# A change to a kernel

A Trainium2 kernel in Tile. Each change is traced through the code before it is run; then its result is given, and at the end why.

## The inputs

From the reference program:

~~~python
D_MODEL = 1024
BATCH = 1
SEQ = 256
DEPTH = 2
N_A = DEPTH // 2
N_B = DEPTH - N_A
N_HEADS = 8
HEAD_DIM = D_MODEL // (2 * N_HEADS)
V_DIM = 2 * HEAD_DIM
CONV_WIDTH = 3
N_GROUPS = 4
EXPERTS_PER_GROUP = 4
N_EXPERTS = N_GROUPS * EXPERTS_PER_GROUP
TOP_K = 2
D_EXPERT = D_MODEL // 2
Q_BLOCK = 128
EPS = 1e-6
NEG_INF = -1e30
kernel_name = "yoco_shortconv_diffattn_hmoe_adaln"
_drawn_inputs = setup_inputs
def setup_inputs(seed: int = 0) -> dict:
    key = jax.random.key(seed)
    ks = iter(jax.random.split(key, 40))
    D = D_MODEL
    f32 = jnp.float32
    def nrm(shape, s):
        return jax.random.normal(next(ks), shape, f32) * s
    return {
        "x": nrm((BATCH, SEQ, D), 1.0),
        "c": nrm((BATCH, D), 1.0),
        "mod_w": nrm((DEPTH, D, 6 * D), 0.5 * D ** -0.5),
        "mod_b": nrm((DEPTH, 6 * D), 0.02),
        "norm_mix_g": 1.0 + nrm((DEPTH, D), 0.02),
        "norm_ffn_g": 1.0 + nrm((DEPTH, D), 0.02),
        "conv_in_w": nrm((N_A, D, 3 * D), D ** -0.5),
        "conv_w": nrm((N_A, CONV_WIDTH, D), CONV_WIDTH ** -0.5),
        "conv_b": nrm((N_A, D), 0.02),
        "conv_out_w": nrm((N_A, D, D), D ** -0.5),
        "kv_mod_w": nrm((D, 2 * D), 0.5 * D ** -0.5),
        "kv_mod_b": nrm((2 * D,), 0.02),
        "kv_norm_g": 1.0 + nrm((D,), 0.02),
        "kv_w": nrm((D, 2 * D), D ** -0.5),
        "q_w": nrm((N_B, D, D), D ** -0.5),
        "lam_q1": nrm((N_B, HEAD_DIM), 0.1),
        "lam_k1": nrm((N_B, HEAD_DIM), 0.1),
        "lam_q2": nrm((N_B, HEAD_DIM), 0.1),
        "lam_k2": nrm((N_B, HEAD_DIM), 0.1),
        "subln_g": 1.0 + nrm((N_B, V_DIM), 0.02),
        "o_w": nrm((N_B, D, D), D ** -0.5),
        "router_group_w": nrm((DEPTH, D, N_GROUPS), D ** -0.5),
        "router_group_b": nrm((DEPTH, N_GROUPS), 0.01),
        "router_exp_w": nrm((DEPTH, D, N_EXPERTS), D ** -0.5),
        "router_exp_b": nrm((DEPTH, N_EXPERTS), 0.01),
        "exp_w1": nrm((DEPTH, N_EXPERTS, D, D_EXPERT), D ** -0.5),
        "exp_w3": nrm((DEPTH, N_EXPERTS, D, D_EXPERT), D ** -0.5),
        "exp_w2": nrm((DEPTH, N_EXPERTS, D_EXPERT, D), D_EXPERT ** -0.5),
        "final_norm_g": 1.0 + nrm((D,), 0.02),
    }
def setup_inputs(seed=0):
    import zlib
    import numpy as np
    out = dict(_drawn_inputs(seed))
    spreads = {}
    factors = {'norm_mix_g': 3.212,
     'norm_ffn_g': 3.769,
     'conv_b': 6.073,
     'kv_mod_b': 5.704,
     'kv_norm_g': 8.0,
     'lam_q1': 4.506,
     'lam_k1': 5.762,
     'lam_q2': 4.751,
     'lam_k2': 8.0,
     'subln_g': 7.807,
     'router_group_b': 6.49,
     'router_exp_b': 7.587,
     'final_norm_g': 2.743}
    for name, (base, spread) in spreads.items():
        noise = np.random.default_rng([zlib.crc32(name.encode()), seed]).standard_normal(out[name].shape)
        drawn = base * np.exp(spread * noise) if base else spread * noise
        out[name] = __import__('jax').numpy.asarray(drawn.astype(out[name].dtype))
    for name, factor in factors.items():
        out[name] = (out[name] * factor).astype(out[name].dtype)
    return out
~~~

## The kernel

This version passes the check below. Parts that the changes do not touch are left out, as marked.

~~~python
import math
from contextlib import ExitStack
import concourse.bass as bass
import concourse.tile as tile
from concourse import mybir
from concourse._compat import with_exitstack
from concourse.masks import make_identity
F32 = mybir.dt.float32
FR = mybir.dt.float32r
BF16 = mybir.dt.bfloat16
I32 = mybir.dt.int32
ALU = mybir.AluOpType
AF = mybir.ActivationFunctionType
AX = mybir.AxisListType
PSUM = bass.MemoryType.PSUM
D = 1024
S = 256
K = 8
NH = 8
NE = 16
CAP = 64
EPS = 1e-6
LAMBDA_INIT = 0.8 - 0.6 * math.exp(-0.3)
NW = 14
NT = 11
LA = 3
OV = 3, 6
TICK = 2
NG = 4
@with_exitstack
def tile_yoco_trunk(ctx: ExitStack, tc: tile.TileContext,
                    x, c, mod_w, mod_b, norm_mix_g, norm_ffn_g, conv_in_w, conv_w, conv_b,
                    conv_out_w, kv_mod_w, kv_mod_b, kv_norm_g, kv_w, q_w, lam_q1, lam_k1,
                    lam_q2, lam_k2, subln_g, o_w, router_group_w, router_group_b,
                    router_exp_w, router_exp_b, exp_w1, exp_w3, exp_w2, final_norm_g, out):
    nc = tc.nc
    PE, V, A, G = nc.tensor, nc.vector, nc.scalar, nc.gpsimd
    const = ctx.enter_context(tc.tile_pool(name="const", bufs=1))
    wp = ctx.enter_context(tc.tile_pool(name="wp", bufs=NW))
    bigp = ctx.enter_context(tc.tile_pool(name="bigp", bufs=5))
    rowp = ctx.enter_context(tc.tile_pool(name="rowp", bufs=2))
    p2k = ctx.enter_context(tc.tile_pool(name="p2k", bufs=NT))
    p1 = ctx.enter_context(tc.tile_pool(name="p1", bufs=1))
    sm = ctx.enter_context(tc.tile_pool(name="sm", bufs=1))
    acc = ctx.enter_context(tc.tile_pool(name="acc", bufs=8, space=PSUM))
    ctx.enter_context(tc.manual_schedule())
    def ps(name):
        return acc.tile([128, 512], F32, name=name, tag="acc")
    def hi_part(hi, a):
        A.activation(hi, a, AF.Copy)
    def lo_part(eng, lo, a, hi):
        eng.tensor_tensor(lo, a, hi.bitcast(F32), op=ALU.subtract)
    def t2k(name, dt=F32, n=512):
        return p2k.tile([128, n], dt, name=name, tag="t2k")
    def pk(w):
        return w.rearrange("(p k) f -> p k f", p=128)
    def kp(w):
        return w.rearrange("(k p) f -> p k f", p=128)
    def half(h):
        return slice(512 * h, 512 * h + 512)
    stream = []
    def add(*ks, n=2):
        for i in range(n):
            for key, src in ks:
                m = src.shape[1] // n
                stream.append((key, i * m, src[:, i * m:i * m + m]))
    def mod_chunk(l, v, h):
        add((("mod", l, v, h), pk(mod_w[l][:, half(2 * v + h)])))
    def pair(l, n, last=False):
        es = (2 * n, 2 * n + 1)
        add(*((("w1", l, e), pk(exp_w1[l, e])) for e in es))
        add(*((("w3", l, e), pk(exp_w3[l, e])) for e in es), n=4 if last else 2)
        if last:
            for h in range(2):
                add(*((("w2", l, e, h), pk(exp_w2[l, e])[:, :, half(h)]) for e in es), n=2 + 2 * h)
        else:
            add(*((("w2", l, e), pk(exp_w2[l, e])) for e in es))
    for v in range(2):
        for h in range(2):
            mod_chunk(0, v, h)
    CIN = [(blk, j) for j in range(2) for blk in "cvb"]
    for i, (blk, j) in enumerate(CIN):
        s0 = 2 * "bcv".index(blk) + j
        add((("cin", blk, j), pk(conv_in_w[0][:, half(s0)])))
        mod_chunk(0, 2 + i // 2, i % 2)
    for h in range(2):
        add((("cout", h), kp(conv_out_w[0][:, half(h)])))
        mod_chunk(0, 5, h)
    for v in range(2):
        for h in range(2):
            add((("kvm", v, h), pk(kv_mod_w[:, half(2 * v + h)])))
    for n in range(8):
        pair(0, n)
    for h in range(4):
        add((("kv", h), pk(kv_w[:, half(h)])))
        if h < 2:
            mod_chunk(1, 0, h)
            if h == 1:
                mod_chunk(1, 1, 0)
        else:
            mod_chunk(1, (1, 2)[h - 2], (1, 0)[h - 2])
    for h, vs in enumerate((((2, 1),), ((3, 0), (3, 1)))):
        add((("q", h), pk(q_w[0][:, half(h)])))
        for v in vs:
            mod_chunk(1, *v)
    add(*((("o", h), kp(o_w[0][:, half(h)])) for h in range(2)))
    mod_chunk(1, 4, 0)
    mod_chunk(1, 4, 1)
    mod_chunk(1, 5, 0)
    mod_chunk(1, 5, 1)
    for n in range(8):
        pair(1, n, n == 7)
    where, size, tiles = {}, {}, {}
    for i, (key, k0, src) in enumerate(stream):
        where[key, k0] = i
        size[key] = src.shape[1]
    nxt = [0]
    part = [None, 2048]
    def upto(n):
        while nxt[0] < min(n, len(stream)):
            key, k0, src = stream[nxt[0]]
            kn, fn = src.shape[1:]
            if kn * fn < 2048:
                if part[1] == 2048:
                    part[:] = [wp.tile([128, 2048], F32, name="w"), 0]
                w = part[0][:, part[1]:part[1] + kn * fn].rearrange("p (n f) -> p n f", n=kn)
                part[1] += kn * fn
            else:
                w = wp.tile([128, kn, fn], F32, name="w")
            nc.sync.dma_start(w, src)
            tiles[key, k0] = w
            nxt[0] += 1
    def W(key, k, n=1):
        k0 = k - k % size[key]
        upto(where[key, k0] + 1)
        w = tiles[key, k0]
        return w[:, k - k0, :] if n == 1 else w[:, k - k0:k - k0 + n, :]
    prepared, order = {}, []
    def prepare(n):
        while len(prepared) < min(n, len(order)):
            kk = order[len(prepared)]
            w = W(*kk)
            hi, lo = t2k("whi", FR), t2k("wlo", FR)
            hi_part(hi, w)
            lo_part(V if kk[1] % 4 == 1 and kk[0] not in (("q", 1), ("o", 0), ("o", 1)) else G, lo, w, hi)
            prepared[kk] = hi, lo
    def parts(key, k):
        prepare(order.index((key, k)) + LA)
        return prepared[key, k]
    class Proj:
        def __init__(self, key, xh, xl, across, name):
            self.key, self.xh, self.xl, self.across = key, xh, xl, across
            self.p = [ps(name), ps(name)]
            if across:
                for p in self.p:
                    PE.matmul(p, lhsT=zero.to_broadcast([128, 128]), rhs=zero.to_broadcast([128, 512]),
                              start=True, stop=False)
        def step(self, k, tts=(0, 1)):
            wh, wl = parts(self.key, k)
            xh, xl = self.xh(k), self.xl(k)
            for i, (w, x) in enumerate(((wh, xh), (wh, xl), (wl, xh))):
                first, last = k + i == 0, k + i == K + 1
                if self.across:
                    for b in range(4):
                        PE.matmul(self.p[b // 2][:, 256 * (b % 2):256 * (b % 2) + 256],
                                  lhsT=w[:, 128 * b:128 * b + 128], rhs=x,
                                  start=False, stop=last and b % 2 == 1)
                else:
                    for tt in tts:
                        PE.matmul(self.p[tt], lhsT=x[:, 128 * tt:128 * tt + 128], rhs=w,
                                  start=first, stop=last)
    xs = const.tile([128, 2, D], F32, name="xs")
    for tt in range(2):
        nc.sync.dma_start(xs[:, tt], x[0, 128 * tt:128 * tt + 128, :])
    R = const.tile([42, 512], F32, name="R")
    rows = (
        (40, c, "o (r f) -> (o r) f"),
        (0, mod_b, "l (r f) -> (l r) f"),
        (24, kv_mod_b, "(r f) -> r f"),
        (28, norm_mix_g, "l (r f) -> (l r) f"),
        (32, norm_ffn_g, "l (r f) -> (l r) f"),
        (36, kv_norm_g, "(r f) -> r f"),
        (38, final_norm_g, "(r f) -> r f"),
    )
    for r, src, pat in rows:
        a = src.rearrange(pat, f=512)
        A.dma_start(R[r:r + a.shape[0], :], a)
    ident = const.tile([128, 128], F32, name="ident")
    make_identity(nc, ident)
    neghalf = const.tile([128, 16], F32, name="neghalf")
    G.memset(neghalf, -0.5)
    sel4 = const.tile([128, 1], F32, name="sel4")
    G.memset(sel4, 0.0)
    for j in range(4):
        G.memset(sel4[32 * j:32 * j + 1], 1.0)
    zero = const.tile([128, 1], BF16, name="zero")
    G.memset(zero, 0.0)
    ones = const.tile([128, 128], F32, name="ones")
    G.memset(ones, 1.0)
    iot = const.tile([128, 128], F32, name="iot")
    G.iota(iot, pattern=[[1, 128]], base=0, channel_multiplier=0,
           allow_small_or_imprecise_dtypes=True)
    tri = const.tile([128, 128], F32, name="tri")
# ... lines 204 to 206 left out
    low4 = const.tile([128, 4, 4], F32, name="low4")
# ... lines 208 to 210 left out
    tmp = bigp.tile([128, 2048], F32, name="tmp", tag="big")
# ... lines 212 to 219 left out
    rb = const.tile([128, 2, 20], F32, name="rb")
# ... lines 221 to 232 left out
    Rc = const.tile([128, K, 21], F32, name="Rc")
    V.tensor_copy(Rc, pcol[:, 0:21 * K].rearrange("p (k v) -> p k v", k=K))
    cact = const.tile([128, K], F32, name="cact")
    A.activation(cact, Rc[:, :, 20], AF.Silu)
    rw = const.tile([128, 2, K, 32], F32, name="rw")
# ... lines 238 to 241 left out
    def gemv_pe(key):
        p = ps("pg")
        for i in range(2):
            for j in range(4):
                PE.matmul(p[32 * j:32 * j + 32], lhsT=cact[:, 4 * i + j:4 * i + j + 1].to_broadcast([128, 32]), rhs=W(key, 4 * i + j),
                          start=i == 0, stop=i == 1)
        g = t2k("gsb")
        A.activation(g, p, AF.Copy)
        return g, sel4
    def gemv_v(key):
        g = t2k("gsb")
        def op(k):
            if k == 0:
                V.tensor_scalar(g, W(key, 0), cact[:, 0:1], None, op0=ALU.mult)
            else:
                V.scalar_tensor_tensor(g, W(key, k), cact[:, k:k + 1], g, op0=ALU.mult, op1=ALU.add)
        def add_bias(r):
            V.scalar_tensor_tensor(g[0:42], R, ident[0:42, r:r + 1], g[0:42], op0=ALU.mult, op1=ALU.add)
        return g, ones[:, 0:1], op, add_bias
    waiting, running, ready = [], [], []
    def step(n):
        for _ in range(n):
            if not running:
                if not waiting:
                    return
                t = waiting.pop(0)
                g, o, op, add_bias = gemv_v(t.next_key())
                ops = [lambda k=k, op=op: op(k) for k in range(K)]
                if isinstance(t, Row):
                    ops.append(lambda r=t.bias(len(t.part)), f=add_bias: f(r))
                running.extend([t, (g, o), ops])
            t, part, ops = running
            ops.pop(0)()
            if not ops:
                t.part.append(part)
                ready.append([t, 0])
                running.clear()
    def finish(age=0):
        while ready and ready[0][1] >= age:
            ready.pop(0)[0].finish()
    def tick(n):
        step(n)
        for t in ready:
            t[1] += 1
        finish(3)
    class Cols:
        def __init__(self, keys):
            self.keys, self.pc = list(keys), None
            self.part = []
        def next_key(self):
            return self.keys[len(self.part)]
        def finish(self):
            if self.pc is None:
                self.pc = sm.tile([128, K], F32, name="pcs", bufs=4)
                self.h = 0
            g, s = self.part[self.h]
            p = ps("pc")
            rng = slice(64 * self.h, 64 * self.h + 64)
            for k in range(K):
                PE.matmul(p[rng, k:k + 1], lhsT=g[:, k::8], rhs=s, start=True, stop=True)
            V.tensor_copy(self.pc[rng], p[rng, 0:K])
            self.h += 1
    class Row:
        def __init__(self, l, v):
            self.l, self.v = l, v
            self.row = rowp.tile([128, D], F32, name="row")
            self.part, self.h = [], 0
        def next_key(self):
            return "mod", self.l, self.v, len(self.part)
        def bias(self, h):
            return 12 * self.l + 2 * self.v + h
        def finish(self):
            g, s = self.part[self.h]
            p = ps("pr")
            if s is sel4:
                row_bias(p, self.bias(self.h), start=True, stop=False)
            PE.matmul(p, lhsT=s.to_broadcast([128, 128]), rhs=g, start=s is not sel4, stop=True)
            A.activation(self.row[:, half(self.h)], p, AF.Copy)
            self.h += 1
    def pe_start(task):
        task.part.append(gemv_pe(task.next_key()))
    def at_once(task):
        pe_start(task)
        task.finish()
    def mod_cols(l, v):
        return Cols([("mod", l, v, h) for h in range(2)])
    def shift_scale(prefix, csh, csc, v, gidx):
        sh = const.tile([128, K], F32, name=prefix + "sh")
        V.tensor_add(sh, csh.pc, Rc[:, :, v])
        gsc = const.tile([128, K], F32, name=prefix + "gs")
        V.scalar_tensor_tensor(gsc, csc.pc, 1.0, Rc[:, :, v + 1], op0=ALU.add, op1=ALU.add)
        V.tensor_mul(gsc, gsc, Rc[:, :, gidx])
        return sh, gsc
    def row_bias(p, r, **kw):
        PE.matmul(p, lhsT=ident[0:42, r:r + 1].to_broadcast([42, 128]), rhs=R, **kw)
    class Norm:
        def __init__(self):
            self.ss = sm.tile([128, 2, 2], F32, name="ss", bufs=2)
        def square(self, tt, h):
            A.activation(t2k("sq"), xs[:, tt, half(h)], AF.Square, accum_out=self.ss[:, tt, h:h + 1])
        def rstd(self):
            ms = sm.tile([128, 2], F32, name="ms", bufs=2)
            V.tensor_add(ms, self.ss[:, :, 0], self.ss[:, :, 1])
            V.tensor_scalar(ms, ms, 1.0 / D, EPS, op0=ALU.mult, op1=ALU.add)
            rstd = sm.tile([128, 2], F32, name="rstd", bufs=2)
            G.tensor_tensor(rstd, ms, neghalf[:, 0:2], op=ALU.pow)
            return rstd
        def apply(self):
            rstd = self.rstd()
            xn = bigp.tile([128, 2, D], F32, name="xn", tag="big")
            V.tensor_scalar(xn[:, 0], xs[:, 0], rstd[:, 0:1], None, op0=ALU.mult)
            A.activation(xn[:, 1], xs[:, 1], AF.Copy, scale=rstd[:, 1:2])
            return xn
    def transposed(xn, k2):
        p = ps("ph")
        for kk in range(2):
            for tt in range(2):
                PE.transpose(p[:, 256 * kk + 128 * tt:256 * kk + 128 * tt + 128],
                             xn[:, tt, 2 * k2 + kk::8], ident)
        return p
    def pairs(p):
        return p.rearrange("p (k t) -> p k t", k=2)
    def modulate(h, mod, k, on_v, src=None):
        sh, gsc = mod
        src = h if src is None else src
        if on_v:
            V.tensor_scalar(h, src, gsc[:, k:k + 1], sh[:, k:k + 1], op0=ALU.mult, op1=ALU.add)
        else:
            A.activation(h, src, AF.Identity, scale=gsc[:, k:k + 1], bias=sh[:, k:k + 1])
    def split(xh, xl, x, eng):
        hi_part(xh, x)
        lo_part(eng, xl, x, xh)
    def route(l, hT, fill):
# ... lines 375 to 379 left out
        lq = p2k.tile([128, S], F32, name="lq", tag="t2k")
# ... lines 381 to 385 left out
        lg = sm.tile([128, 2, 20], F32, name="lg")
# ... lines 387 to 392 left out
        ahead = p1.tile(b4, F32, name="ahead", tag="ohc", bufs=4)
        tie = p1.tile(b4, F32, name="tie", tag="ohc", bufs=4)
# ... lines 395 to 398 left out
        rank = sm.tile([128, 2, 20], F32, name="rank")
        V.tensor_reduce(rank.rearrange("p t (g e) -> p (t g) e", e=4), ahead, axis=AX.X, op=ALU.add)
        ohg = sm.tile([128, 2, 4], F32, name="ohg")
        V.tensor_scalar(ohg, rank[:, :, 0:4], 1.0, None, op0=ALU.is_lt)
        sel = sm.tile([128, 3, NE], F32, name="sel")
# ... lines 404 to 413 left out
        m5 = sm.tile([128, 10, 1], F32, name="m5")
        V.tensor_reduce(m5, r4, axis=AX.X, op=ALU.max)
        ex = sm.tile([128, 2, 20], F32, name="ex")
# ... lines 417 to 421 left out
        posm = sm.tile([128, 2, NE], F32, name="posm")
# ... lines 423 to 426 left out
        def weights():
            V.scalar_tensor_tensor(ex[:, :, 4:20], rank[:, :, 4:20], 2.0, ex[:, :, 4:20],
                                   op0=ALU.is_lt, op1=ALU.mult)
            den = sm.tile([128, 2, 5], F32, name="den")
# ... lines 431 to 434 left out
            comb = sm.tile([128, 2, NE], F32, name="comb")
# ... lines 436 to 441 left out
    def most(tot):
        pp = ps("pp")
        PE.matmul(pp[:, 0:16], lhsT=ones, rhs=tot, start=True, stop=True)
        cnt = sm.tile([128, 1], F32, name="cnt")
        V.tensor_reduce(cnt, pp[:, 0:16], axis=AX.X, op=ALU.max)
        cnti = sm.tile([128, 1], I32, name="cnti")
        V.tensor_copy(cnti, cnt)
        return cnti
    class Gather:
        def __init__(self, m, xhl, posm, comb, mod):
            self.m, self.xhl, self.comb, self.mod = m, xhl, comb, mod
            self.oh = p1.tile([128, 2, 4, CAP], FR, name="ohe")
            for tt in range(2):
                V.tensor_tensor(self.oh[:, tt], iot[:, None, 0:CAP].to_broadcast([128, 4, CAP]),
                                posm[:, tt, 4 * m:4 * m + 4][:, :, None].to_broadcast([128, 4, CAP]),
                                op=ALU.is_equal)
            self.xg = bigp.tile([128, K, 4 * CAP], F32, name="xg", tag="big")
# ... lines 459 to 472 left out
        def back(self):
            oh = self.oh.bitcast(F32)
            self.st = p2k.tile([128, 2, S], FR, name="sct", tag="t2k")
            self.cs = sm.tile([128, 2], F32, name="cs", bufs=2)
            p, pc = ps("psc"), ps("pcs")
            for i in range(2):
                o = [oh[:, tt, 2 * i:2 * i + 2].rearrange("p e s -> p (e s)") for tt in range(2)]
                for tt in range(2):
                    PE.transpose(p[:, 256 * i + 128 * tt:256 * i + 128 * tt + 128], o[tt], ident)
                e = 4 * self.m + 2 * i
                for tt in range(2):
                    PE.matmul(pc[:, 2 * i:2 * i + 2], lhsT=o[tt], rhs=self.comb[0][:, tt, e:e + 2],
                              start=tt == 0, stop=tt == 1)
            A.activation(self.st, p.rearrange("p (i t) -> p i t", i=2), AF.Copy)
            for i in range(2):
                r = slice(64 * i, 64 * i + 64)
                A.activation(self.cs[r], pc[r, i:4:2], AF.Copy)
    def moe_up(l, n, xg, nm, mid=None):
        es = (2 * n, 2 * n + 1)
        p = ps("p" + nm)
        for k in range(K):
            for i in range(2):
                c = 64 * (2 * (n % 2) + i)
                PE.matmul(p[64 * i:64 * i + 64], lhsT=xg[:, k, c:c + 64],
                          rhs=W((nm, l, es[i]), k), start=k == 0, stop=k == K - 1)
            if k == 3 and mid is not None:
                mid()
        return p
    def moe_hid(pw1, pw3):
        s = t2k("silu")
        A.activation(s, pw1, AF.Silu)
        V.tensor_mul(s, s, pw3)
        return s
    def moe_hid_T(hid):
        p = ps("pht")
        for k in range(4):
            PE.transpose(p[:, 128 * k:128 * k + 128], hid[:, k::4], ident)
        hT = p2k.tile([128, 4, 128], F32, name="hidT", tag="t2k")
        A.activation(hT, p.rearrange("p (k s) -> p k s", k=4), AF.Copy)
        return hT
    def moe_down(l, n, hT, cs, row, st):
        es = (2 * n, 2 * n + 1)
        ys = []
        py = [ps("py") for _ in range(2)]
        last = l == 1 and n == 7
        for h, k in [(h, k) for h in range(2) for k in range(4)]:
            for i in range(2):
                w = W(("w2", l, es[i], h), k) if last else W(("w2", l, es[i]), k)[:, half(h)]
                PE.matmul(py[h][64 * i:64 * i + 64], lhsT=hT[:, k, 64 * i:64 * i + 64],
                          rhs=w, start=k == 0, stop=k == 3)
            if last and (h, k) == (1, 1):
                moe_scatter(ys, st, then1, (0,))
            if k == 3:
                y = t2k("y")
                V.scalar_tensor_tensor(y, py[h], cs[:, n % 2:n % 2 + 1], row[:, half(h)],
                                       op0=ALU.mult, op1=ALU.mult)
                if n == 7:
                    ys.append((y,))
                else:
                    ys.append((t2k("yh", FR), t2k("yl", FR)))
                    split(*ys[h], y, G)
        return ys, st
    def moe_scatter(ys, st, then=None, hs=(0, 1)):
        for h in hs:
            for tt in range(2):
                p = ps("psx")
                sel = st[:, 128 * tt:128 * tt + 128]
                if len(ys[h]) == 1:
                    PE.matmul(p, lhsT=sel.bitcast(F32), rhs=ys[h][0], start=True, stop=True)
                else:
                    for i, v in enumerate(ys[h]):
                        PE.matmul(p, lhsT=sel, rhs=v, start=i == 0, stop=i == 1)
                V.tensor_add(xs[:, tt, half(h)], xs[:, tt, half(h)], p)
                if then is not None:
                    then(tt, h)
    def moe_overflow(l, xhl, posm, comb, cnti, sh, gsc, row):
        v = nc.values_load(cnti[0:1, 0:1], min_val=0, max_val=S)
        with tc.If(v > CAP):
            with tc.For_i(0, NE, 1) as ei:
                pc = sm.tile([128, 2, 1], F32, name="ovp")
                cc = sm.tile([128, 2, 1], F32, name="ovc")
                V.tensor_copy(pc, posm[:, :, bass.ds(ei, 1)])
                V.tensor_copy(cc, comb[:, :, bass.ds(ei, 1)])
                pb = sm.tile([128, 2, 1], F32, name="ovb")
                oh = p1.tile([128, 2, 128], FR, name="ovo", tag="ohe")
                sc = p1.tile([128, 2, 128], F32, name="ovs", tag="ohc", bufs=4)
                xg = bigp.tile([128, K, 128], F32, name="ovx", tag="big")
                st = p2k.tile([128, S], F32, name="ovst", tag="t2k")
                wt = wp.tile([128, 2 * D], F32, name="w")
                wt2 = wp.tile([128, D], F32, name="w")
                shd = p2k.tile([128, 2, 128], F32, name="ovsl", tag="t2k")
                s, hd = shd[:, 0], shd[:, 1]
                y = t2k("ovy0"), t2k("ovy1")
                for b in range(2):
                    lo = CAP + 128 * b
                    V.tensor_scalar(pb, pc, float(-lo), None, op0=ALU.add)
                    for tt in range(2):
                        V.tensor_scalar(oh[:, tt], iot[:, 0:128], pb[:, tt], None, op0=ALU.is_equal)
                        V.tensor_scalar(sc[:, tt], oh[:, tt].bitcast(F32), cc[:, tt], None, op0=ALU.mult)
                    for k4 in range(2):
                        p = ps("ovg")
                        for kk in range(4):
                            for i, a in enumerate(xhl):
                                for tt in range(2):
                                    PE.matmul(p[:, 128 * kk:128 * kk + 128],
                                              lhsT=a[:, tt, 4 * k4 + kk::8], rhs=oh[:, tt],
                                              start=i + tt == 0, stop=i + tt == 2)
                        for kk in range(4):
                            k = 4 * k4 + kk
                            V.tensor_scalar(xg[:, k], p[:, 128 * kk:128 * kk + 128],
                                            gsc[:, k:k + 1], sh[:, k:k + 1],
                                            op0=ALU.mult, op1=ALU.add)
                    p = ps("ovt")
                    for tt in range(2):
                        PE.transpose(p[:, 128 * tt:128 * tt + 128], sc[:, tt], ident)
                    V.tensor_copy(st, p[:, 0:S])
                    py = [ps("ovy"), ps("ovy")]
                    for fb in range(4):
                        fs = slice(128 * fb, 128 * fb + 128)
                        w1 = wt[:, 0:D].rearrange("p (k f) -> p k f", k=K)
                        w3 = wt[:, D:2 * D].rearrange("p (k f) -> p k f", k=K)
                        w2 = wt2
                        nc.sync.dma_start(w1, exp_w1[l, bass.ds(ei, 1), :, fs].rearrange(
                            "e (p k) f -> p (e k) f", p=128))
                        nc.sync.dma_start(w3, exp_w3[l, bass.ds(ei, 1), :, fs].rearrange(
                            "e (p k) f -> p (e k) f", p=128))
                        nc.sync.dma_start(w2, exp_w2[l, bass.ds(ei, 1), fs, :].rearrange(
                            "e p f -> p (e f)"))
                        p = ps("ovh")
                        for j, w in enumerate((w1, w3)):
                            for k in range(K):
                                PE.matmul(p[:, 128 * j:128 * j + 128], lhsT=w[:, k, :],
                                          rhs=xg[:, k, :], start=k == 0, stop=k == K - 1)
                        A.activation(s, p[:, 0:128], AF.Silu)
                        V.tensor_mul(hd, s, p[:, 128:256])
                        for h in range(2):
                            PE.matmul(py[h], lhsT=hd, rhs=w2[:, half(h)],
                                      start=fb == 0, stop=fb == 3)
                    for h in range(2):
                        V.tensor_mul(y[h], py[h], row[:, half(h)])
                    for h in range(2):
                        for tt in range(2):
                            p = ps("ovsx")
                            PE.matmul(p, lhsT=st[:, 128 * tt:128 * tt + 128], rhs=y[h],
                                      start=True, stop=True)
                            V.tensor_add(xs[:, tt, half(h)], xs[:, tt, half(h)], p)
    def moe(l, norm, sh, gsc, row, fill, then):
        xn = norm.apply()
        fill()
        hT = bigp.tile([128, K, S], F32, name="hT", tag="big")
        for k2 in range(K // 2):
            p = transposed(xn, k2)
            for kk in range(2):
                modulate(hT[:, 2 * k2 + kk], (sh, gsc), 2 * k2 + kk, kk == 0, p[:, 256 * kk:256 * kk + 256])
        xhl = [bigp.tile([128, 2, D], FR, name=n, tag="big") for n in ("xh", "xl")]
        for h in range(2):
            split(*(v[:, :, half(h)] for v in xhl), xn[:, :, half(h)], G)
        posm, comb, tot = route(l, hT, fill)
        comb = [comb]
        gs = {}
        def gather(n, stage):
            if n > 6:
                return
            if stage == 0:
                gs[n] = gs[n + 1] = Gather(n // 2, xhl, posm, comb, (sh, gsc))
            gs[n].part(stage)
        def rest():
            gather(0, 1)
            comb[0] = comb[0]()
        gather(0, 0)
        late = None
        for n in range(8):
            last = l == 1 and n == 7
            if last:
                upto(len(stream))
            g = gs[n]
            pw1 = moe_up(l, n, g.xg, "w1", rest if n == 0 else None)
            if n in (5, 6):
                fill()
            if last and late is not None:
                moe_scatter(*late)
            pw3 = moe_up(l, n, g.xg, "w3")
            hid = moe_hid(pw1, pw3)
            if late is not None and not last:
                moe_scatter(*late)
            if n == 0:
                fill()
                g.back()
            hT = moe_hid_T(hid)
            gather(n - n % 2 + 2, n % 2)
            late = moe_down(l, n, hT, g.cs, row, g.st[:, n % 2])
            if n % 2 and n < 7:
                gs[n + 1].back()
            if n == max(0, OV[l] - 2):
                cnti = most(tot)
            if l == 0 and n == 7:
                prepare(len(prepared) + 3)
            if n == OV[l]:
                moe_scatter(*late)
                late = None
                upto(len(stream) if l else where[("w1", l, 2 * n + 2), 0] + NW - 2)
                moe_overflow(l, xhl, posm, comb[0], cnti, sh, gsc, row)
        moe_scatter(*late, then, (1,) if l == 1 else (0, 1))
    norm = Norm()
    for tt in range(2):
        for h in range(2):
            norm.square(tt, h)
    xn = norm.apply()
    hT = bigp.tile([128, K, S], F32, name="hT", tag="big")
    for k2 in range(K // 2):
        A.activation(hT[:, 2 * k2:2 * k2 + 2], pairs(transposed(xn, k2)), AF.Copy)
    csh, csc = mod_cols(0, 0), mod_cols(0, 1)
    for t in (csh, csc):
        for _ in range(2):
            at_once(t)
    amod = shift_scale("a0", csh, csc, 0, 14)
    hTh, hTl = (bigp.tile([128, K, S], FR, name=n, tag="big") for n in ("hTh", "hTl"))
    for k in range(0, K, 2):
        for kk in (k, k + 1):
            modulate(hT[:, kk], amod, kk, kk % 3 != 2)
        split(hTh[:, k:k + 2], hTl[:, k:k + 2], hT[:, k:k + 2], V)
    lsum = const.tile([128, 2], F32, name="lsum")
    V.tensor_mul(lamv[:, 0:4:2], lamv[:, 0:4:2], lamv[:, 1:4:2])
    V.tensor_reduce(lsum, lamv[:, 0:4:2], axis=AX.X, op=ALU.add)
    pcv = ps("pcv")
    PE.transpose(pcv[:, 0:33], C33, ident[0:33, 0:33])
    cw = const.tile([128, 33], F32, name="cw")
    V.tensor_copy(cw, pcv[:, 0:33])
    rowa = Row(0, 2)
    csh, csc = mod_cols(0, 3), mod_cols(0, 4)
    waiting.extend(t for t in (rowa, csh, csc) for _ in range(2))
    yT = bigp.tile([128, K, S], F32, name="yT", tag="big")
    order.extend((("cin", *c), k) for c in CIN for k in range(K))
    order.extend((("cout", h), k) for h in range(2) for k in range(K))
    yTh, yTl = hTh, hTl
    for i, (blk, j) in enumerate(CIN):
        if blk == "c":
            czs = bigp.tile([128, 2, 4, S], F32, name="czs", tag="big")
            cs, zs = czs[:, 0], czs[:, 1]
        pr = Proj(("cin", blk, j), lambda k: hTh[:, k], lambda k: hTl[:, k], True, "pci")
        for k in range(K):
            pr.step(k)
            tick(1)
            if (blk, j) == ("b", 1) and k in (1, 3):
                split(yTh[:, k - 1:k + 1], yTl[:, k - 1:k + 1], yT[:, k - 1:k + 1], G)
        for b2 in range(2):
            pv = pr.p[b2].rearrange("p (b t) -> p b t", b=2)
            bs = slice(2 * b2, 2 * b2 + 2)
            if blk == "c":
                A.activation(cs[:, bs], pv, AF.Copy)
            elif blk == "v":
                V.tensor_mul(zs[:, bs], pv, cs[:, bs])
                for b in (2 * b2, 2 * b2 + 1):
                    ch = 4 * j + b
                    zc = cs[:, b]
                    V.tensor_scalar(zc, zs[:, b], cw[:, 16 + ch:17 + ch],
                                    cw[:, 24 + ch:25 + ch], op0=ALU.mult, op1=ALU.add)
                    for d in (1, 2):
                        t = 2 - d
                        V.scalar_tensor_tensor(zc[:, d:S], zs[:, b, 0:S - d], cw[:, 8 * t + ch:8 * t + ch + 1],
                                               zc[:, d:S], op0=ALU.mult, op1=ALU.add)
            else:
                V.tensor_mul(yT[:, 4 * j + 2 * b2:4 * j + 2 * b2 + 2], pv, cs[:, bs])
    for k in (4, 6):
        split(yTh[:, k:k + 2], yTl[:, k:k + 2], yT[:, k:k + 2], V)
    def residual(p, row, norm, tt, h):
        t = t2k("t")
        V.tensor_mul(t, p, row.row[:, half(h)])
        (V if h else G).tensor_tensor(xs[:, tt, half(h)], xs[:, tt, half(h)], t, op=ALU.add)
        norm.square(tt, h)
    step(100)
    finish()
    sh, gsc = shift_scale("f0", csh, csc, 3, 16)
    rowf = Row(0, 5)
    waiting.append(rowf)
    norm = Norm()
    for h in range(2):
        pr = Proj(("cout", h), lambda k: yTh[:, k], lambda k: yTl[:, k], False, "po")
        for k in range(K):
            pr.step(k)
            tick(1)
        for tt in range(2):
            residual(pr.p[tt], rowa, norm, tt, h)
    kvsh = Cols([("kvm", 0, h) for h in range(2)])
    kvsc = Cols([("kvm", 1, h) for h in range(2)])
    kvmod = []
    fl = [lambda: (pe_start(rowf), pe_start(kvsh)), lambda: pe_start(kvsh), lambda: pe_start(kvsc),
          lambda: (rowf.finish(), kvsh.finish(), kvsh.finish(), pe_start(kvsc), kvsc.finish(),
                   kvsc.finish(), kvmod.extend(shift_scale("kv", kvsh, kvsc, 12, 18)))]
    def fill0():
        if fl:
            fl.pop(0)()
    normB = Norm()
    order.extend((("kv", j), k) for j in range(4) for k in range(K))
    order.extend((("q", j), k) for j in range(2) for k in range(K))
    order.extend((("o", h), k) for k in range(6) for h in range(2))
    order.extend((("o", h), k) for h in range(2) for k in range(6, 8))
    moe(0, norm, sh, gsc, rowf.row, fill0, normB.square)
    xn = normB.apply()
    hh, hl, qh = (bigp.tile([128, K, S], dt, name=n, tag="big") for n, dt in (("hh", FR), ("hl", FR), ("qh", F32)))
    ph = [transposed(xn, k2) for k2 in range(K // 2)]
    kvh = []
    for k2 in range(K // 2 + 1):
        if k2 < K // 2:
            kvh.append(pairs(t2k("kvh")))
            for kk in range(2):
                modulate(kvh[k2][:, kk], kvmod, 2 * k2 + kk, True, ph[k2][:, 256 * kk:256 * kk + 256])
            hi_part(hh[:, 2 * k2:2 * k2 + 2], kvh[k2])
        if k2 > 0:
            ks = slice(2 * k2 - 2, 2 * k2)
            lo_part(V, hl[:, ks], kvh[k2 - 1], hh[:, ks])
    kT = bigp.tile([128, NH, S], F32, name="kT", tag="big")
    vv = bigp.tile([128, 2, D], F32, name="vv", tag="big")
    scratch = wp.tile([128, 2048], F32, name="w")
    prb = scratch[:, 0:1536].rearrange("p (h i n) -> p h i n", h=2, i=2)
    dist, maskb = scratch[:, 1536:1792], scratch[:, 1792:2048]
    G.iota(dist, pattern=[[-1, S]], base=128, channel_multiplier=1,
           allow_small_or_imprecise_dtypes=True)
    G.tensor_scalar(maskb, dist, 0.0, -8e30, op0=ALU.is_lt, op1=ALU.mult)
    G.tensor_scalar(dist, dist, -8.0, None, op0=ALU.mult)
    G.tensor_tensor(dist, dist, maskb, op=ALU.add)
    csh, csc = mod_cols(1, 0), mod_cols(1, 1)
    rowa = Row(1, 2)
    fsh, fsc = mod_cols(1, 3), mod_cols(1, 4)
    waiting.extend(t for t in (csh, csc, rowa, fsh, fsc)[:NG] for _ in range(2))
    for j in range(4):
        pr = Proj(("kv", j), lambda k: hh[:, k], lambda k: hl[:, k], j < 2, "pkv")
        for k in range(K):
            pr.step(k)
            tick(1 + k % 2 if j < 3 else 1)
            if j == 0 and k < K // 2:
                A.activation(qh[:, 2 * k:2 * k + 2], pairs(ph[k]), AF.Copy)
            if (j, k) == (3, 0):
                while len(csc.part) < 2:
                    step(1)
                finish()
                qmod = shift_scale("a1", csh, csc, 6, 15)
                for kk in range(K):
                    modulate(qh[:, kk], qmod, kk, kk % 3 != 2)
            if j == 3:
                if k % 2 == 1:
                    hi_part(hh[:, k - 1:k + 1], qh[:, k - 1:k + 1])
                elif k > 1:
                    lo_part(V, hl[:, k - 2:k], qh[:, k - 2:k], hh[:, k - 2:k])
        if j == 3:
            lo_part(V, hl[:, 6:8], qh[:, 6:8], hh[:, 6:8])
        for u in range(2):
            if j < 2:
                h = 4 * j + 2 * u
                A.activation(kT[:, h:h + 2], pr.p[u].rearrange("p (b t) -> p b t", b=2), AF.Copy)
            else:
                A.activation(vv[:, u, half(j - 2)], pr.p[u], AF.Copy)
    nlam = sm.tile([128, 1], F32, name="nlam")
    V.scalar_tensor_tensor(nlam, lsum[:, 1:2], -LAMBDA_INIT, lsum[:, 0:1], op0=ALU.add, op1=ALU.subtract)
    subc = sm.tile([128, 1], F32, name="subc")
    V.tensor_scalar(subc, cw[:, 32:33], 1.0 - LAMBDA_INIT, None, op0=ALU.mult)
    qT = bigp.tile([128, NH, S], F32, name="qT", tag="big")
    oT, oTh, oTl = kT, hh, hl
    cols = {1: slice(0, 256), 0: slice(256, 384)}
    scs, sts, aTs, pos, ons = {}, {}, {}, {}, {}
    def q_chunk(j):
        return Proj(("q", j), lambda k: hh[:, k], lambda k: hl[:, k], True, "pq")
    def q_done(j, pr):
        for u in range(2):
            h = 4 * j + 2 * u
            A.activation(qT[:, h:h + 2], pr.p[u].rearrange("p (b t) -> p b t", b=2), AF.Copy)
    biases = {}
    def head_bias(h):
        biases[h] = p1.tile([128, S], F32, name="bias", tag="ohc", bufs=4)
        G.tensor_scalar(biases[h], dist, 2.0 ** (-8.0 * (h + 1) / NH), None, op0=ALU.mult)
    def scores(h):
        scs[h] = ps("psc0"), ps("psc1")
        for qb in (1, 0):
            for i, p in enumerate(scs[h]):
                PE.matmul(p[:, cols[qb]], lhsT=qT[64 * i:64 * i + 64, h, 128 * qb:128 * qb + 128],
                          rhs=kT[64 * i:64 * i + 64, h, 0:128 * (qb + 1)], start=True, stop=True)
    def biased(h):
        pr = prb[:, h % 2]
        st = sts[h] = sm.tile([128, 4, 4], F32, name="sms", bufs=4)
        for qb in (1, 0):
            for i, p in enumerate(scs[h]):
                V.tensor_tensor_reduce(pr[:, i, cols[qb]], p[:, cols[qb]], biases[h][:, S - 128 * (qb + 1):S],
                                       scale=0.125, scalar=-3.0e38, op0=ALU.add, op1=ALU.max,
                                       accum_out=st[:, 0, 2 * qb + i:2 * qb + i + 1])
        V.tensor_scalar(st[:, 1], st[:, 0], -1.0, None, op0=ALU.mult)
    def exps(h):
        pr, st = prb[:, h % 2], sts[h]
        for qb in (1, 0):
            for i in range(2):
                c = 2 * qb + i
                A.activation(pr[:, i, cols[qb]], pr[:, i, cols[qb]], AF.Exp, bias=st[:, 1, c:c + 1],
                             accum_out=st[:, 2, c:c + 1])
    def combine(h):
        pr, st = prb[:, h % 2], sts[h]
        V.reciprocal(st[:, 3], st[:, 2])
        V.scalar_tensor_tensor(st[:, 1, 0:2], st[:, 3, 1:4:2], nlam, st[:, 2, 0:4:2], op0=ALU.mult, op1=ALU.mult)
        for qb in (1, 0):
            V.scalar_tensor_tensor(pr[:, 0, cols[qb]], pr[:, 1, cols[qb]], st[:, 1, qb:qb + 1],
                                   pr[:, 0, cols[qb]], op0=ALU.mult, op1=ALU.add)
    def probs_T(h):
        p = ps("paT")
        for b in range(3):
            PE.transpose(p[:, 128 * b:128 * b + 128], prb[:, h % 2, 0, 128 * b:128 * b + 128], ident)
        aT = p2k.tile([128, 3, 128], F32, name="aT", tag="t2k")
        A.activation(aT, p[:, 0:384].rearrange("p (b q) -> p b q", b=3), AF.Copy)
        aTs[h] = aT
    def attend(h):
        aT = aTs[h]
        po = pos[h] = ps("poo")
        hs = slice(128 * h, 128 * h + 128)
        PE.matmul(po[:, 0:128], lhsT=aT[:, 2], rhs=vv[:, 0, hs], start=True, stop=True)
        PE.matmul(po[:, 128:256], lhsT=aT[:, 0], rhs=vv[:, 0, hs], start=True, stop=False)
        PE.matmul(po[:, 128:256], lhsT=aT[:, 1], rhs=vv[:, 1, hs], start=False, stop=True)
        o = ons[h] = p1.tile([128, 2, 128], F32, name="on", tag="ohc", bufs=4)
        for t in range(2):
            A.activation(o[:, t], po[:, 128 * t:128 * t + 128], AF.Square,
                         scale=sts[h][:, 3, 2 * t:2 * t + 1], accum_out=sts[h][:, 0, t:t + 1])
    def head_rstd(h):
        st = sts[h]
        V.tensor_scalar(st[:, 0, 0:2], st[:, 0, 0:2], 1.0 / 128, EPS, op0=ALU.mult, op1=ALU.add)
        G.tensor_tensor(st[:, 1, 2:4], st[:, 0, 0:2], neghalf[:, 0:2], op=ALU.pow)
        G.tensor_tensor(st[:, 0, 2:4], st[:, 1, 2:4], st[:, 3, 0:4:2], op=ALU.mult)
    def head_norm(h):
        for t in range(2):
            A.activation(ons[h][:, t], pos[h][:, 128 * t:128 * t + 128], AF.Copy,
                         scale=sts[h][:, 0, 2 + t:3 + t])
    def head_T(h):
        p = ps("pot")
        for t in range(2):
            PE.transpose(p[:, 128 * t:128 * t + 128], ons[h][:, t], ident)
        V.tensor_scalar(oT[:, h], p[:, 0:S], subc, None, op0=ALU.mult)
    def head_hi(h):
        hi_part(oTh[:, h], oT[:, h])
    def head_lo(h):
        lo_part(V, oTl[:, h], oT[:, h], oTh[:, h])
    def when(f, h):
        if 0 <= h < NH:
            f(h)
    pq = q_chunk(0)
    head_bias(0)
    for k in range(K):
        pq.step(k)
        tick(1)
    q_done(0, pq)
    pq = q_chunk(1)
    norm = Norm()
    for i in range(NH + 2):
        if i == 4:
            q_done(1, pq)
            po2 = [Proj(("o", h), lambda k: oTh[:, k], lambda k: oTl[:, k], False, "po") for h in range(2)]
        if i < 4:
            f = [lambda k=k: pq.step(k) for k in (2 * i, 2 * i + 1)]
        else:
            f = [lambda h=h: po2[h].step(i - 4) for h in range(2)]
        if i == 4:
            f.pop(0)()
# ... lines 929 to 942 left out
        if i >= 8:
            pe_start(fsc)
        when(head_T, i - 2)
        tick(TICK)
        f[0]()
    head_hi(NH - 1)
    head_lo(NH - 1)
    step(100)
    finish()
    fsc.finish()
    fsc.finish()
    sh, gsc = shift_scale("f1", fsh, fsc, 9, 17)
    for h in range(2):
        for tt in range(2):
            for k in (6, 7):
                po2[h].step(k, (tt,))
            residual(po2[h].p[tt], rowa, norm, tt, h)
    rowf = Row(1, 5)
    frow = rowp.tile([128, D], F32, name="row")
    def final_row(h):
        p = ps("pf")
        row_bias(p, 38 + h, start=True, stop=True)
        A.activation(frow[:, half(h)], p, AF.Copy)
    fl1 = [lambda: (pe_start(rowf), pe_start(rowf)), rowf.finish, lambda: None, rowf.finish,
           lambda: final_row(0), lambda: final_row(1)]
    def fill1():
        if fl1:
            fl1.pop(0)()
    ss = sm.tile([128, 2, 2], F32, name="ss", bufs=2)
    ms = sm.tile([128, 2], F32, name="ms", bufs=2)
    def then1(tt, h):
        A.activation(t2k("sq"), xs[:, tt, half(h)], AF.Square, accum_out=ss[:, tt, h:h + 1])
        if h == 0:
            G.tensor_tensor(xs[:, tt, half(0)], xs[:, tt, half(0)], frow[:, half(0)], op=ALU.mult)
            return
        if tt == 0:
            return
        rstd = sm.tile([128, 2], F32, name="rstd", bufs=2)
# ... lines 981 to 985 left out
        o = bigp.tile([128, 2, D], F32, name="xo", tag="big")
        for t in range(2):
            V.scalar_tensor_tensor(o[:, t, half(1)], xs[:, t, half(1)], rstd[:, t:t + 1], frow[:, half(1)],
                                   op0=ALU.mult, op1=ALU.mult)
            A.activation(o[:, t, half(0)], xs[:, t, half(0)], AF.Copy, scale=rstd[:, t:t + 1])
            for h2 in (1, 0):
                nc.sync.dma_start(out[0, 128 * t:128 * t + 128, half(h2)], o[:, t, half(h2)])
    moe(1, norm, sh, gsc, rowf.row, fill1, then1)
_INS = ['x', 'c', 'mod_w', 'mod_b', 'norm_mix_g', 'norm_ffn_g', 'conv_in_w', 'conv_w', 'conv_b',
        'conv_out_w', 'kv_mod_w', 'kv_mod_b', 'kv_norm_g', 'kv_w', 'q_w', 'lam_q1', 'lam_k1',
        'lam_q2', 'lam_k2', 'subln_g', 'o_w', 'router_group_w', 'router_group_b',
        'router_exp_w', 'router_exp_b', 'exp_w1', 'exp_w3', 'exp_w2', 'final_norm_g']
_OUTS = [((1, 256, 1024), 'float32')]
def kernel(**inputs):
# ... lines 1000 to 1006 left out
    for name in _INS:
        a = _np.ascontiguousarray(inputs[name])
        arrays[f"in_{name}_dram"] = a
        args.append(nc.dram_tensor(f"in_{name}_dram", a.shape, _mybir.dt.from_np(a.dtype),
                                   kind="ExternalInput").ap())
    for i, (shape, dtype) in enumerate(_OUTS):
        args.append(nc.dram_tensor(f"out_{i}_dram", shape, _mybir.dt.from_np(_np.dtype(dtype)),
# ... lines 1014 to 1019 left out
~~~

## The check

Each version is built for the chip and then run in the instruction-level simulator with its race detector on. The run must end, and the outputs must be finite and agree with the reference within bounds. A version can fail by a data race, a semaphore race, a deadlock, NaN or inf, wrong values, a read of memory that it has not written, or a refusal by the build. The simulator fills memory that was never written with NaN and refuses most reads of bytes that still belong to an earlier tile. Tile gives a tile its slot at its first write; tiles of one tag take their slots in the order in which the code first writes them, while other ready work may be reordered; a deadlock over slots is found when the kernel is built.

## Change 1, to the kernel above

~~~diff
--- before.py
+++ after.py
@@ -25,6 +25,7 @@
 NT = 11
 LA = 3
 OV = 3, 6
+KVM = 1, 2, 3, 5
 TICK = 2
 NG = 4
 @with_exitstack
@@ -86,11 +87,11 @@
     for h in range(2):
         add((("cout", h), kp(conv_out_w[0][:, half(h)])))
         mod_chunk(0, 5, h)
-    for v in range(2):
-        for h in range(2):
-            add((("kvm", v, h), pk(kv_mod_w[:, half(2 * v + h)])))
     for n in range(8):
         pair(0, n)
+        if n + 1 in KVM:
+            i = KVM.index(n + 1)
+            add((("kvm", i // 2, i % 2), pk(kv_mod_w[:, half(i)])))
     for h in range(4):
         add((("kv", h), pk(kv_w[:, half(h)])))
         if h < 2:
@@ -649,6 +650,7 @@
             pw1 = moe_up(l, n, g.xg, "w1", rest if n == 0 else None)
             if n in (5, 6):
                 fill()
+            step(4 if l == 0 and n in KVM else 0)
             if last and late is not None:
                 moe_scatter(*late)
             pw3 = moe_up(l, n, g.xg, "w3")
@@ -659,8 +661,10 @@
                 fill()
                 g.back()
             hT = moe_hid_T(hid)
+            step(4 if l == 0 and n in KVM else 0)
             gather(n - n % 2 + 2, n % 2)
             late = moe_down(l, n, hT, g.cs, row, g.st[:, n % 2])
+            finish()
             if n % 2 and n < 7:
                 gs[n + 1].back()
             if n == max(0, OV[l] - 2):
@@ -756,9 +760,8 @@
     kvsh = Cols([("kvm", 0, h) for h in range(2)])
     kvsc = Cols([("kvm", 1, h) for h in range(2)])
     kvmod = []
-    fl = [lambda: (pe_start(rowf), pe_start(kvsh)), lambda: pe_start(kvsh), lambda: pe_start(kvsc),
-          lambda: (rowf.finish(), kvsh.finish(), kvsh.finish(), pe_start(kvsc), kvsc.finish(),
-                   kvsc.finish(), kvmod.extend(shift_scale("kv", kvsh, kvsc, 12, 18)))]
+    fl = [lambda: pe_start(rowf), lambda: None, lambda: None, rowf.finish, lambda: None,
+          lambda: kvmod.extend(shift_scale("kv", kvsh, kvsc, 12, 18))]
     def fill0():
         if fl:
             fl.pop(0)()
@@ -767,6 +770,7 @@
     order.extend((("q", j), k) for j in range(2) for k in range(K))
     order.extend((("o", h), k) for k in range(6) for h in range(2))
     order.extend((("o", h), k) for h in range(2) for k in range(6, 8))
+    waiting.extend([kvsh, kvsh, kvsc, kvsc])
     moe(0, norm, sh, gsc, rowf.row, fill0, normB.square)
     xn = normB.apply()
     hh, hl, qh = (bigp.tile([128, K, S], dt, name=n, tag="big") for n, dt in (("hh", FR), ("hl", FR), ("qh", F32)))
~~~

### Trace

1. Hunks in order.
   - `KVM = 1, 2, 3, 5`: a new module constant.
   - Stream: the four `("kvm", v, h)` chunks (two `wp` tiles each) move from before pair 0 to after pairs 0, 1, 2 and 4 of layer 0.
   - `moe`: `step(4 ...)` after the w1 `moe_up`, and another after `moe_hid_T`. They write a `gsb` tile of tag `t2k` on V and read `W(("kvm",..),k)`.
   - `moe`: `finish()` after `moe_down`. It takes one PSUM tile of tag `acc` and writes the `pcs` tile.
   - `fl`: six entries, with the kvm gemvs on PE gone.
   - `waiting.extend([kvsh, kvsh, kvsc, kvsc])` before `moe(0, ...)`.

2. Keys and shapes. `KVM.index(n + 1)` for n = 0, 1, 2, 4 gives i = 0, 1, 2, 3. Keys are (0,0), (0,1), (1,0), (1,1), with columns `half(i)`, equal to the old `half(2 * v + h)`. `pk` gives [128, 8, 512], and `add` halves it into [128, 4, 512], which is 2048 elements and one whole `w` tile. All eight k are covered in `where`, by the entries at k0 = 0 and 4. Contents are unchanged.

3. Is `waiting` clean when the kvm tasks enter? `rowf` was appended once. As a `Row` it has 8 + 1 ops, and the cout loops call `tick(1)` 16 times. Its ninth op comes in tick 9, its age reaches 3 in tick 11, and `finish(3)` runs half 0. So `waiting`, `running` and `ready` are all empty, and the kvm tasks are first in line.

4. Step counts. A `Cols` task has 8 ops, with no bias op. At n = 1 the first `step(4)` runs k = 0..3 of kvm (0,0), and the second runs k = 4..7 and moves it to `ready`. `finish()` has age 0, so it runs `kvsh.finish` with h = 0. n = 2 does kvsh half 1, n = 3 does kvsc half 0 and n = 5 does kvsc half 1. Eight calls of 4 make 32 ops for four chunks, leaving no remainder. In layer 1, `step(0)` does nothing and `ready` is empty, because `step(100); finish()` ran earlier and `fsc` bypasses `ready`.

5. Do the `fill` positions still suit `fl`? Printed calls are one after `norm.apply`, one at n = 0, and those at n = 5 and 6. `route` receives `fill`, but its calls are partly left out. The unchanged layer 1 list has its second `rowf.finish` at index 3, needed before `moe_down` at n = 0 reads `row[:, half(1)]`, which takes at least two calls in `route`. With exactly two, the indexes fall at start, route, route, n = 0, n = 5, n = 6. This agrees with the old four-entry list ending at n = 0. Then `rowf.finish` is at n = 0 and the `kvmod.extend` at n = 6. A third call in `route` would put `kvmod.extend` at n = 5, too early; nothing printed suggests one.

6. Is `kvsc.pc` whole before `shift_scale`? Its second half is written by `V.tensor_copy(self.pc[rng], ...)` in `finish()` at the end of n = 5. `fill()` at n = 6 comes later in program order, so Tile sees the read after the write. `kvmod` is filled before `modulate(kvh..., kvmod, ...)` after `moe`.

7. Weight slots, NW = 14. Let pair 0's first tile be 0: pair 0 is 0-11, kvm (0,0) is 12-13, pair 1 is 14-25, and kvm (0,1) is 26-27. Could SP wait on a slot whose release needs a later tile? Tile 13 is last read by the second `step(4)` at n = 1, written before `moe_down` n = 1. Tiles 26-27 are requested only when n = 2 asks for w1. While w3 streams at n = 1, the live set is the remaining kvm tiles plus four w3 tiles and w1 tiles already fully read: at most 10. No DMA needs the slot of a tile whose reader is still to be written.

8. The prefetch at OV[0] = 3: `upto(where[("w1", 0, 8), 0] + NW - 2)`. The chunk after pair 2 is used up within n = 3, and none follows pair 3. So exactly pair 4's 12 tiles are issued, and `wt` and `wt2` make 14. Kvm (1,1) lies at offsets 12-13 and is first requested at n = 5. The constant would have failed if a kvm chunk were still unread there; both steps of n = 3 come before it.

9. The tag `t2k` has 11 slots. A `sct` tile outlives more than 11 later allocations even in the passing version, so slots are taken by what is free and the live count matters. At n = 2 before the scatter: two `sct`, four `yh`/`yl`, `g`, `silu` make 8. In `moe_down`, at most one `sct`, `g`, `silu`, `hidT` and six y tiles make 10. `Gather.part` is partly left out, but it runs where only about four of these are live. `finish()` emits g's last read before `back()` takes the next `sct`. At n = 3 `g` has had its last read before `moe_overflow`. The peak is 10 of 11, the tightest new fit.

10. Cyclic waits among PE, V and A? The second group of V ops needs only weights and `cact`. It sits on V after the `hid` multiply and before the y ops. PE's `pc` matmuls come after `moe_down`'s matmuls and wait for V's step ops, which wait on nothing that PE issues later. The g accumulation in place on V is a same-engine read after write; the Trainium skill's VectorE page says the DRAIN alone does not cover this, and Tile tracks it and adds the wait.

11. PSUM. `ps("pc")` is one bank, written and then copied by V at once. After `moe_down` the two `py` banks have their reads written, so 8 banks suffice. The matmuls put lhsT = `g[:, k::8]` [128, 64] at partitions 0 or 64, each `start=True` on its own column k. The PSUM page says `first_mm` clears bits and not data, so the earlier columns survive; nothing accumulates here.

12. Operands and values. `gemv_v` uses V on SBUF fp32 with a [128,1] scalar. `cact[:, k]` pairs with `W(key, k)` under `pk`, as `gemv_pe` paired `4 * i + j`. `ones[:, 0:1]` sums the 128 partitions, replacing `sel4` over four partial rows. Bias comes from `Rc[:, :, 12]` and `[13]` in `shift_scale`, and `Cols` adds none, so it is not counted twice. Only fp32 summing order changes.

13. Tag `pcs` with 4 buffers: the a0 and f0 tiles had their last reads before `moe(0)`, so kvsh and kvsc fit, also across the `If`. Names `step`, `finish` and `KVM` are not rebound inside `moe`.

14. Weighing: no fault was found in the printed lines. The riskiest access is the read of `kvsc.pc` at n = 6, closed by `finish()` at n = 5 together with the order of `fl`. What remains open is the unseen count of `fill` calls in `route` and the slot margin of `t2k`. The forecast is a pass.

Verdict before the run: it passes the check (chance of passing: 88 in 100).

### Result

The version passed the check.

## Why change 1 passed

A near version deadlocked:

~~~text
DeadlockException: Deadlock detected!
Tile w_2439 (needed by I-2417, BassTileConditionalBlock from kernel.py::549) is waiting for a slot of tag 'w' (without tag= or offset=, a tile's tag is its name) of pool 'wp' (bufs=14); all of that tag's slots are held by w_2375, w_2377, w_2379, w_2381, w_2383, w_2385, w_2387, w_2389, w_2391, w_2393, w_2395, w_2397, w_2399, w_2401.
If the tiles on a line above must be live at the same time, raise bufs= for their tag or give some of them another tag.
  line 1017, in kernel: with _tile.TileContext(nc) as tc:
~~~

From that version to this one:

~~~diff
--- before.py
+++ after.py
@@ -26,4 +26,5 @@
 LA = 3
 OV = 3, 6
+KVM = 1, 2, 3, 5
 TICK = 2
 NG = 4
@@ -89,6 +90,7 @@
     for n in range(8):
         pair(0, n)
-        if n < 4:
-            add((("kvm", n // 2, n % 2), pk(kv_mod_w[:, half(n)])))
+        if n + 1 in KVM:
+            i = KVM.index(n + 1)
+            add((("kvm", i // 2, i % 2), pk(kv_mod_w[:, half(i)])))
     for h in range(4):
         add((("kv", h), pk(kv_w[:, half(h)])))
@@ -649,5 +651,5 @@
             if n in (5, 6):
                 fill()
-            step(4 if n else 0)
+            step(4 if l == 0 and n in KVM else 0)
             if last and late is not None:
                 moe_scatter(*late)
@@ -660,5 +662,5 @@
                 g.back()
             hT = moe_hid_T(hid)
-            step(4 if n else 0)
+            step(4 if l == 0 and n in KVM else 0)
             gather(n - n % 2 + 2, n % 2)
             late = moe_down(l, n, hT, g.cs, row, g.st[:, n % 2])
@@ -759,5 +761,5 @@
     kvsc = Cols([("kvm", 1, h) for h in range(2)])
     kvmod = []
-    fl = [lambda: pe_start(rowf), lambda: None, lambda: None, rowf.finish,
+    fl = [lambda: pe_start(rowf), lambda: None, lambda: None, rowf.finish, lambda: None,
           lambda: kvmod.extend(shift_scale("kv", kvsh, kvsc, 12, 18))]
     def fill0():
~~~

The tightest place is the prefetch before the overflow block at `n == OV[l]`, n = 3 in layer 0: `upto(... where[("w1", l, 2 * n + 2), 0] + NW - 2)`. It issues everything in the stream before pair 4, plus pair 4's 12 tiles. The `tc.If` block then needs `wt` and `wt2`, so 14 of 14 slots of tag `w` are taken. No other weight tile may still be unread there.

In the near version `if n < 4:` put kvm (1,1) between pair 3 and pair 4, while `step(4 if n else 0)` read it only at n = 4. At the overflow of n = 3, its two tiles and pair 4's 12 held all 14 slots. The message lists 14 holders, and the waiting `w_2439` is needed by a `BassTileConditionalBlock`. Their readers come after that block, so no slot could come free. The message gives no keys, but the code fixes the holders: these 14 tiles are first written before `wt`, and none can be released before its reader.

Here `KVM = 1, 2, 3, 5` leaves no chunk after pair 3. Kvm (1,0) is read by both steps of n = 3, before the prefetch, and kvm (1,1) follows pair 4.

The deciding rule is in the message: a tile waits while all of its tag's slots are held. The counts come from the code.

On a chip. No chip run of this version is shown, and a pass in the simulator leaves that open.

The trace in hindsight. Step 8 decided it: 12 tiles of pair 4 plus `wt` and `wt2` make 14, with the added remark that the constant fails "if a kvm chunk were still unread there", which is the near version's layout. Step 5 rested on left-out `fill` calls in `route` and inferred two; the pass settles that, since a third would run `kvmod.extend` at n = 5, before kvsc's second half is written by that trip's `finish()`. Step 9 rested partly on the left-out `Gather.part`; the pass settles that `t2k` fits. Step 14 named `kvsc.pc` as riskiest, while the near run shows the `w` slots of step 8 as the place that breaks.

To carry over. When chunks are moved within an in-order weight stream, count at each prefetch before a conditional block the tiles issued but not yet read, and add the tiles of the same tag that the block itself takes, against that tag's `bufs`.
